# A change to a kernel

A Trainium2 kernel in raw Bass. Each change is traced through the code before it is run; then its result is given, and at the end why.

## The inputs

From the reference program:

~~~python
D_MODEL = 1024
BATCH = 1
SEQ = 512
DEPTH = 2
CHUNK = 64
Q_BLOCK = 128
D_FF = 2816
EPS = 1e-6
ROPE_BASE = 10000.0
ROPE_DIM = 32
MLA_HEADS = 8
MLA_Q_RANK = 256
MLA_KV_RANK = 128
MLA_NOPE = 64
MLA_ROPE = ROPE_DIM
MLA_V = 64
GLA_HEADS = 4
GLA_DK = 32
GLA_DV = 64
GLA_GATE_RANK = 16
GLA_TAU = 16.0
RET_HEADS = 4
RET_DK = ROPE_DIM
RET_DV = 64
MLA_WIDTH = MLA_HEADS * MLA_V
GLA_WIDTH = GLA_HEADS * GLA_DV
RET_WIDTH = RET_HEADS * RET_DV
MIX_WIDTH = MLA_WIDTH + GLA_WIDTH + RET_WIDTH
IN_SPLITS = (
    MLA_Q_RANK, MLA_KV_RANK, MLA_ROPE,
    GLA_HEADS * GLA_DK, GLA_HEADS * GLA_DK, GLA_WIDTH,
    GLA_GATE_RANK, GLA_WIDTH,
    RET_HEADS * RET_DK, RET_HEADS * RET_DK, RET_WIDTH,
    RET_WIDTH,
)
D_IN = sum(IN_SPLITS)
kernel_name = "hybrid_mla_gla_retention_macaron"
_drawn_inputs = setup_inputs
def setup_inputs(seed: int = 0) -> dict:
    key = jax.random.key(seed)
    ks = jax.random.split(key, 24)
    f32 = jnp.float32
    nrm = lambda k, shape, fan_in: jax.random.normal(k, shape, f32) * (fan_in ** -0.5)
    gain = lambda k, n: 1.0 + 0.02 * jax.random.normal(k, (DEPTH, n), f32)
    x = jax.random.normal(ks[0], (BATCH, SEQ, D_MODEL), f32)
    offset = jax.random.randint(ks[1], (BATCH, 1), 0, SEQ, dtype=jnp.int32)
    positions = offset + jnp.arange(SEQ, dtype=jnp.int32)[None, :]
    return {
        "x": x,
        "positions": positions,
        "ffn1_pre_g": gain(ks[2], D_MODEL),
        "ffn1_post_g": gain(ks[3], D_MODEL),
        "ffn1_w_gate": nrm(ks[4], (DEPTH, D_MODEL, D_FF), D_MODEL),
        "ffn1_w_up": nrm(ks[5], (DEPTH, D_MODEL, D_FF), D_MODEL),
        "ffn1_w_down": nrm(ks[6], (DEPTH, D_FF, D_MODEL), D_FF),
        "mix_pre_g": gain(ks[7], D_MODEL),
        "mix_post_g": gain(ks[8], D_MODEL),
        "w_in": nrm(ks[9], (DEPTH, D_MODEL, D_IN), D_MODEL),
        "mla_q_norm_g": gain(ks[10], MLA_Q_RANK),
        "mla_w_q_up": nrm(ks[11], (DEPTH, MLA_Q_RANK, MLA_HEADS * (MLA_NOPE + MLA_ROPE)), MLA_Q_RANK),
        "mla_kv_norm_g": gain(ks[12], MLA_KV_RANK),
        "mla_w_kv_up": nrm(ks[13], (DEPTH, MLA_KV_RANK, MLA_HEADS * (MLA_NOPE + MLA_V)), MLA_KV_RANK),
        "gla_w_gate_up": nrm(ks[14], (DEPTH, GLA_GATE_RANK, GLA_HEADS * GLA_DK), GLA_GATE_RANK),
        "gla_b_gate": 0.1 * jax.random.normal(ks[15], (DEPTH, GLA_HEADS * GLA_DK), f32),
        "gla_norm_g": gain(ks[16], GLA_DV),
        "ret_norm_g": gain(ks[17], RET_DV),
        "w_out": nrm(ks[18], (DEPTH, MIX_WIDTH, D_MODEL), MIX_WIDTH),
        "ffn2_pre_g": gain(ks[19], D_MODEL),
        "ffn2_post_g": gain(ks[20], D_MODEL),
        "ffn2_w_gate": nrm(ks[21], (DEPTH, D_MODEL, D_FF), D_MODEL),
        "ffn2_w_up": nrm(ks[22], (DEPTH, D_MODEL, D_FF), D_MODEL),
        "ffn2_w_down": nrm(ks[23], (DEPTH, D_FF, D_MODEL), D_FF),
    }
def setup_inputs(seed=0):
    import zlib
    import numpy as np
    out = dict(_drawn_inputs(seed))
    spreads = {}
    factors = {'mla_q_norm_g': 8.0,
     'mla_kv_norm_g': 7.035,
     'gla_norm_g': 14.664,
     'ret_norm_g': 15.744,
     'ffn2_pre_g': 3.818,
     'ffn2_post_g': 5.538}
    for name, (base, spread) in spreads.items():
        noise = np.random.default_rng([zlib.crc32(name.encode()), seed]).standard_normal(out[name].shape)
        drawn = base * np.exp(spread * noise) if base else spread * noise
        out[name] = __import__('jax').numpy.asarray(drawn.astype(out[name].dtype))
    for name, factor in factors.items():
        out[name] = (out[name] * factor).astype(out[name].dtype)
    return out
~~~

## The kernel

This version passes the check below. Parts that the changes do not touch are left out, as marked.

~~~python
from contextlib import ExitStack
import concourse.bass as bass
from concourse import mybir
ALU = mybir.AluOpType
ACT = mybir.ActivationFunctionType
F32 = mybir.dt.float32
F32R = mybir.dt.float32r
I32 = mybir.dt.int32
AX_X = mybir.AxisListType.X
P = 128
SEQ = 512
D = 1024
DT = D // P
DEPTH = 2
FF = 2816
FT = FF // P
CHUNK = 64
NCHUNK = SEQ // CHUNK
BLK = SEQ // P
EPS = 1e-6
TAU = 16.0
HEADS = 8
NOPE, ROPE, DV = 64, 32, 64
QK = NOPE + ROPE
QR, KVR = 256, 128
GH, DK = 4, 32
GV = GH * DV
# ... lines 28 to 33 left out
SLAB = 8 * P
STAGES = 3 * DEPTH
# ... lines 36 to 56 left out
BLOCK = KH * P
# ... lines 58 to 95 left out
def hybrid_trunk(nc, x_in, positions, stream, gains_in, norm_gains, w_q_up, w_kv_up, w_gate_up, b_gate, consts, out):
    ctx = ExitStack()
    with ctx:
# ... lines 99 to 101 left out
        def sem(name, times, before=0):
            made = ctx.enter_context(nc.semaphore(name))
            per_layer[made], ahead[made] = times, before
            return made
        def counter(layer):
            def due(semaphore, n):
                return layer * per_layer[semaphore] + n + ahead[semaphore]
            return due
        ps = ctx.enter_context(nc.psum_tensor("ps", [P, 8, 512], F32))
# ... lines 111 to 117 left out
        xH = sb("xH", [P, DT, SEQ], F32R)
        xL = sb("xL", [P, DT, SEQ], F32R)
        raw = sb("raw", [P, 2, 2 * SLAB])
        WH = sb("WH", [P, 2, 2 * SLAB], F32R)
        WL = sb("WL", [P, 2, 2 * SLAB], F32R)
# ... lines 123 to 140 left out
        rstd_f = sb("rstd_f", [P, BLK])
# ... lines 142 to 164 left out
        with ExitStack() as between:
            norm_g = sb("norm_g", [P, 2, D], F32, between)
            step = sb("step", [P, D], F32, between)
# ... lines 168 to 186 left out
        v_tok = sb("v_tok", [P, BLK, 2 * GV])
# ... lines 188 to 248 left out
        pair_done = sem("pair_done", 0)
# ... lines 250 to 252 left out
        row_landed = sem("row_landed", 0)
        row_spread = sem("row_spread", 0)
        norm_g_landed = sem("norm_g_landed", 0)
        start_ready = sem("start_ready", 0)
        f_ready = sem("f_ready", 0)
        sum_f_ready = sem("sum_f_ready", 0)
        mean_f_ready = sem("mean_f_ready", 0)
        rstd_f_ready = sem("rstd_f_ready", 0)
        x_ready = sem("x_ready", 0)
# ... lines 262 to 297 left out
        u2_ready = sem("u2_ready", 0)
        u3_ready = sem("u3_ready", 0)
        u4_ready = sem("u4_ready", 0)
        gate_sum_ready = sem("gate_sum_ready", 0)
        hH_ready = sem("hH_ready", 0)
# ... lines 303 to 314 stand in the diff
        rope_ready = sem("rope_ready", 1)
        latent_sq = sem("latent_sq", 3)
        latent_summed = sem("latent_summed", 1)
        latent_logged = sem("latent_logged", 1)
        latent_root = sem("latent_root", 2)
# ... lines 320 to 380 left out
        def _(sp):
            def load_pair(p):
                sp.dma_start(raw[:, p % 2, :], stream[p]).then_inc(landed[p % 2], 16)
            def load_norm_gains(k):
# ... lines 385 to 392 stand in the diff
            for b in range(2, BLK):
                sp.dma_start(x[:, b, :], x_in[:, b, :]).then_inc(x_landed[b], 16)
            load_pair(1)
            sp.dma_start(gains_all[:], gains_in.rearrange("l p g -> p l g")).then_inc(gains_landed, 16)
            for stage in range(STAGES):
                base, pairs = first_pair_of(stage), MIX_PAIRS if stage % 3 == 1 else FFN_PAIRS
                for p in range(base, base + pairs):
                    if p < 2:
                        continue
                    sp.wait_ge(wH_ready, p - 1)
                    sp.wait_ge(wL_ready, p - 1)
                    if p == base + FT + 6:
                        sp.wait_ge(pair_done, base + FT + 2)
                        load_norm_gains(stage + 1)
                    load_pair(p)
                if stage % 3 == 1:
                    sp.wait_ge(q_psum, HEADS * (stage // 3 + 1))
                    sp.wait_ge(k_psum, HEADS // 2 * (stage // 3 + 1))
# ... lines 411 to 419 stand in the diff
            pe.wait_ge(start_ready, 1)
            pe.wait_ge(row_landed, 16)
            for a in range(2):
                last = mm(ps[:, 6 + a, :], ones_row[0:1, :], norm_g[0:1, 1, a * SEQ:(a + 1) * SEQ], start=True, stop=True)
            last.then_inc(row_spread, 1)
            pe.wait_ge(ident_landed, 16)
            def three(dst, wh, wl, xh, xl, start, stop):
                mm(dst, wh, xh, start=start, stop=False)
                mm(dst, wh, xl, start=False, stop=False)
                return mm(dst, wl, xh, start=False, stop=stop)
# ... lines 430 to 432 left out
            def turn_block(stage, b):
                pe.wait_ge(xn_ready, BLK * stage + b + 1)
                for t in range(DT):
# ... lines 436 to 438 left out
            def half_pair(slot, banks, half, widths, middle):
                tok = slice(half * SEQ // 2, (half + 1) * SEQ // 2)
                for k in range(DT):
                    if k in middle:
                        turn_block(*middle[k])
                    for j in range(2):
                        at = j * SLAB + k * P
                        last = three(ps[0:widths[j], banks[j], tok], wH(slot)[:, at:at + widths[j]],
                                     wL(slot)[:, at:at + widths[j]], xH[:, k, tok], xL[:, k, tok],
                                     k == 0, k == DT - 1)
                return last
            def first_half(base):
                tok = slice(0, SEQ // 2)
                def part(w, xs, start, stop):
                    for k in range(DT):
                        for j in range(2):
                            at = j * SLAB + k * P
# ... lines 456 to 463 left out
            def enter(stage, base, widths=(P, P)):
# ... lines 465 to 468 left out
                else:
# ... lines 470 to 473 left out
                    lower.then_inc(pair_done, 1)
# ... lines 475 to 478 left out
                half_pair(2, (0, 1), 1, (P, P), {}).then_inc(pair_done, 1)
                half_pair(slot_of(stage, 1), (2, 3), 1, widths, {}).then_inc(pair_done, 1)
            for layer in range(DEPTH):
                due = counter(layer)
                def tiles_pair(p, slot, banks, middle=None):
                    wait_pair(p)
                    for k in range(DT):
                        if k == DT // 2 and middle is not None:
                            middle()
                        for j in range(2):
                            at = j * SLAB + k * P
# ... lines 490 to 492 left out
                def down_tile(slot, d, held, first, last_pair):
                    b, half = divmod(d, 2)
                    tok = slice(b * P, (b + 1) * P)
                    for j in range(2):
                        cols = slice(j * SLAB + half * SEQ, j * SLAB + (half + 1) * SEQ)
# ... lines 498 to 501 left out
                def down_pair(p, slot, held, first, order=range(2 * BLK), emptied=None):
# ... lines 503 to 507 left out
                    last.then_inc(pair_done, 1)
                def last_pairs(stage, p, slots, held):
                    for b in range(BLK):
                        for n in range(3):
# ... lines 512 to 515 left out
                            for d in (2 * b, 2 * b + 1):
                                last = down_tile(slots[n], d, held[n], False, n == 2)
                                if n == 2:
                                    last.then_inc(f_ready, 1)
                                elif d == 2 * BLK - 1:
                                    last.then_inc(pair_done, 1)
                def product(dst, slot, j, xh, xl):
                    for k in range(KH):
                        at = j * BLOCK + k * P
# ... lines 525 to 527 left out
                def seven(p, h_free, n, j, t_count):
# ... lines 529 to 534 left out
                    product(ps[:, b0, early], sums_at, 3, xH[:, 0:KH, early], xL[:, 0:KH, early]).then_inc(p1_done, 1)
# ... lines 536 to 544 left out
                    product(ps[:, b0 + 1, late], rest_at, 0, xH[:, KH:DT, late], xL[:, KH:DT, late]).then_inc(p3_done, 1)
                    pe.wait_ge(u3_ready, n + 1)
                    product(ps[:, b0 + 2, late], rest_at, 1, xH[:, KH:DT, early], xL[:, KH:DT, early]).then_inc(pair_done, 1)
# ... lines 548 to 560 left out
                        return [(held_h(TH, n)[:, a * SEQ:(a + 1) * SEQ], held_h(TL, n)[:, a * SEQ:(a + 1) * SEQ]) for a in range(2)]
                    down_pair(base + FT, 0, hidden(0), True, order=FFN_START, emptied=n0 + FT)
                    for n in range(1, 8):
                        down_pair(base + FT + n, n % 2, hidden(n), False)
                    last_pairs(stage, base + FT + 8, (0, 4, 3), (hidden(8), hidden(9), hidden(10)))
# ... lines 566 to 581 stand in the diff
                    pe.wait_ge(in_kept, due(in_kept, 2))
                    pair(3, (0, 1))
                    pe.wait_ge(in_kept, due(in_kept, 4))
                    pe.wait_ge(mix_landed, due(mix_landed, 16 * 7))
                    for b in range(BLK):
                        dst = ps[:, 7, b * P:(b + 1) * P]
# ... lines 588 to 608 stand in the diff
                        mm(ps[:, 7, :], rot, rk[:], start=True, stop=True).then_inc(rot_ready, 1)
                    pair(7, (2, 3), middle=rotate_rk)
                    pe.wait_ge(gate_silu, due(gate_silu, 2))
                    mm(ps[0:QK, 1, :], rot[NOPE:QK, 0:QK], krgg[NOPE:QK, :], start=True, stop=True).then_inc(rot_ready, 1)
                    pe.wait_ge(k_ready, due(k_ready, 3))
# ... lines 614 to 621 left out
                    def make_values(b):
                        tok = slice(b * P, (b + 1) * P)
                        three(ps[:, RING[b], :], ckvH[:, tok], ckvL[:, tok], wvH[:], wkvL[:, HEADS * NOPE:],
                              True, True).then_inc(vm_psum, 1)
                    def make_q(h):
# ... lines 627 to 636 left out
                        for k in range(2):
                            at = (k * HEADS + h) * P
                            last = three(ps[:, QK_BANK, :], WH[:, 0, at:at + P], WL[:, 0, at:at + P],
                                         mq_parts[:, k, :], mq_parts[:, 2 + k, :], k == 0, k == 1)
                        last.then_inc(q_psum, 1)
                    def make_k(i):
# ... lines 643 to 646 left out
                        cols = slice(2 * i * NOPE, (2 * i + 2) * NOPE)
# ... lines 648 to 676 left out
                    def linear_values(b):
                        pe.wait_ge(gr_ready, due(gr_ready, b + 1))
                        pe.wait_ge(low_kept, due(low_kept, b + 1))
                        for kind, (attn, state) in enumerate(((attn_g, s_gla), (attn_r, s_ret))):
                            for h in range(GH):
                                rows = slice(DV * (h % 2), DV * (h % 2 + 1))
                                at = (2 * kind + h // 2) * P
# ... lines 684 to 701 left out
                    def linear_spread(t):
# ... lines 703 to 705 left out
                        for c in range(BLK):
                            tok = slice(c * P, (c + 1) * P)
# ... lines 708 to 743 left out
                    def values(p):
# ... lines 745 to 754 left out
                    def spread_shares(i):
# ... lines 756 to 759 left out
                        for b in range(BLK):
                            tok = slice(b * P, (b + 1) * P)
# ... lines 762 to 818 left out
                    last.then_inc(pair_done, 1)
# ... lines 820 to 826 left out
        def _(act):
            af = nc.scalar.activation
            steps = [0]
            for layer in range(DEPTH):
# ... lines 831 to 835 left out
                def high(p, m, raw_slot, slot, done):
                    act.wait_ge(landed[raw_slot], 16 * (m + 1))
                    act.wait_ge(pair_done, done)
                    af(wH(slot), raw[:, raw_slot, :], ACT.Copy).then_inc(wH_ready, 1)
                def high_at(base, i):
                    high(base + i, (base + i) // 2, (base + i) % 2, i % 2, base + i - 1)
                def high_half(base, i, j):
                    act.wait_ge(landed[(base + i) % 2], 16 * ((base + i) // 2 + 1))
                    if i == IN_PAIRS:
                        act.wait_ge(pair_done, base + IN_PAIRS)
                    else:
                        act.wait_ge(q_psum, due(q_psum, HEADS))
                    half = slice(j * SLAB, (j + 1) * SLAB)
                    last = af(WH[:, (i + 1) % 2, half], raw[:, (base + i) % 2, half], ACT.Copy)
                    if j:
                        last.then_inc(wH_ready, 1)
                def high_next(stage, base, i):
# ... lines 853 to 855 left out
                    elif i == 0 and stage:
                        act.wait_ge(pair_done, first_pair_of(stage - 1) + FT)
                    elif stage:
                        act.wait_ge(f_ready, 2 * BLK * (stage - 1) + (1 if i == 1 else 2 * BLK))
                    af(wH(slot_of(stage, i)), raw[:, (base + i) % 2, :], ACT.Copy).then_inc(wH_ready, 1)
                def square_f(stage, b):
                    for d in (2 * b, 2 * b + 1):
                        act.wait_ge(f_ready, 2 * BLK * (stage - 1) + d + 1)
                        if b:
                            act.wait_ge(sum_f_ready, 2 * BLK * (stage - 1) + d - 1)
                        af(squares[:, 0, d % 2 * SEQ:(d % 2 + 1) * SEQ], ps[:, d, :], ACT.Square,
                           scale=1.0 / (32.0 * SHARES[(stage - 1) % 3]),
                           accum_out=sum_f[:, d:d + 1]).then_inc(sum_f_ready, 1)
                def square_x(stage, b):
                    if stage:
                        act.wait_ge(x_ready, BLK * (stage - 1) + b + 1)
# ... lines 872 to 877 left out
                def high_x(stage, b):
                    act.wait_ge(x_turned, BLK * stage + b + 1)
                    af(block_of(xH, b), turned_block(b), ACT.Copy).then_inc(xH_ready, 1)
                def enter(stage, base):
# ... lines 882 to 889 stand in the diff
                        high_next(0, base, 1)
                        high_x(0, 2)
                        high_x(0, 3)
                        high_next(0, base, 2)
                    else:
# ... lines 895 to 900 left out
                        high_x(stage, 0)
                        square_f(stage, 2)
                        square_x(stage, 2)
                        high_x(stage, 1)
# ... lines 905 to 907 left out
                        high_x(stage, 2)
                        high_x(stage, 3)
                def hidden(n, p, banks, first=False):
                    act.wait_ge(pair_done, p + 1)
                    if not first:
                        act.wait_ge(h_ready, n)
                    af(gate_sum[:], ps[:, banks[0], :], ACT.Silu).then_inc(silu_ready, 1)
                def high_t(t, made, count):
                    act.wait_ge(made, count)
                    af(TH[:, t], T[:, t], ACT.Copy).then_inc(tH_ready, 1)
                def high_sums(n, j, raw_slot, free, count):
                    act.wait_ge(free, count)
                    act.wait_ge(s2_made, n + 1)
                    slot = sums_slot(j)
                    af(wH(slot)[:, 0:3 * BLOCK], sums[:, 0:3].rearrange("p s i -> p (s i)"), ACT.Copy)
                    af(wH(slot)[:, 3 * BLOCK:4 * BLOCK], raw[:, raw_slot, 0:BLOCK], ACT.Copy).then_inc(sumsH_ready, 1)
                def high_rest(n, j, raw_slot, free, count):
                    act.wait_ge(free, count)
                    act.wait_ge(s4_made, n + 1)
                    slot = rest_slot(j)
                    af(wH(slot)[:, 0:BLOCK], sums[:, 3], ACT.Copy)
                    af(wH(slot)[:, BLOCK:3 * BLOCK], raw[:, raw_slot, BLOCK:3 * BLOCK], ACT.Copy).then_inc(wH_ready, 1)
                def split_high(f_stage, base, n):
# ... lines 931 to 933 left out
                    else:
                        act.wait_ge(pair_done, base + FT + n - 3)
                    af(held_h(TH, n), h[:, 2 * n:2 * n + 2, :].rearrange("p f i -> p (f i)"), ACT.Copy).then_inc(hH_ready, 1)
                def ffn(stage, f_stage, base):
                    n0, s0 = FT * f_stage, len(FAST) * f_stage
                    enter(stage, base)
                    for b in (2, 3):
                        act.wait_ge(xL_ready, BLK * stage + b + 1)
                        af(x_late[:, :, (b - 2) * P:(b - 1) * P], turned_block(b), ACT.Copy).then_inc(x_late_ready, 1)
# ... lines 943 to 951 left out
                    def fast(i, j, more=True):
                        f, n = ROUND_F * i + 3 + j, s0 + ROUND_F * i + j
                        act.wait_ge(p1_done, n + 1)
                        af(p1[:], ps[:, j % 2 * 4, 0:HALF], ACT.Copy).then_inc(p1_kept, 1)
# ... lines 956 to 980 left out
                def mixer(stage, base):
                    enter(stage, base)
                    act.wait_ge(f_ready, 2 * BLK * stage)
# ... lines 984 to 994 left out
                    act.wait_ge(sine_ready, due(sine_ready, 1))
                    af(sin[:], sin[:], ACT.Sin).then_inc(sine_ready, 1)
                    act.wait_ge(in_kept, due(in_kept, 3))
                    for j in range(2):
# ... lines 999 to 1013 stand in the diff
                    af(kf[:], kf[:], ACT.Ln, bias=1.0).then_inc(soft_ready, 1)
                    act.wait_ge(latent_summed, due(latent_summed, 1))
# ... lines 1016 to 1022 stand in the diff
                    for n in range(NCHUNK):
                        tok = slice(n * CHUNK, (n + 1) * CHUNK)
                        last = af(zg[:, tok], ps[:, 7, tok], ACT.Exp, bias=b_last[:, n:n + 1], scale=-1.0)
                    last.then_inc(exp_ready, 1)
# ... lines 1027 to 1030 left out
                    act.wait_ge(pair_done, base + 7)
                    act.wait_ge(mix_landed, due(mix_landed, 16 * 7))
                    af(WH[:, 0, :], wq[:].rearrange("p k c -> p (k c)"), ACT.Copy).then_inc(wqH_ready, 1)
                    for t in range(4):
                        if t == 2:
                            act.wait_ge(latent_ready, due(latent_ready, 2))
                            act.wait_ge(wqL_ready, due(wqL_ready, 1))
                            af(mq_parts[:, 0:2, :], mq[:], ACT.Copy).then_inc(mqH_ready, 1)
                            af(wvH[:], wkv[:, HEADS * NOPE:], ACT.Copy).then_inc(wkvH_ready, 1)
                            act.wait_ge(mqL_ready, due(mqL_ready, 1))
                            act.wait_ge(latent_ready, due(latent_ready, 3))
                            af(ckvH[:], ckv[:], ACT.Copy).then_inc(ckvH_ready, 1)
                            af(wkH[:], wkv[:, 0:HEADS * NOPE], ACT.Copy).then_inc(wkvH_ready, 1)
                        if t % 2 == 0:
                            act.wait_ge(pair_done, base + 7 + t // 2)
# ... lines 1046 to 1048 left out
                    af(kt_gla[:].rearrange("p b f -> p (b f)"), ps[:, 6, :], ACT.Copy).then_inc(kt_kept, 1)
                    act.wait_ge(kt_psum, due(kt_psum, 2))
                    af(kt_ret[:].rearrange("p b f -> p (b f)"), ps[:, 7, :], ACT.Copy).then_inc(kt_kept, 1)
                    def keep_q(h):
# ... lines 1053 to 1056 left out
                        af(q_of[h % 4][r, :], ps[r, QK_BANK, :], ACT.Copy).then_inc(q_kept, 1)
                    def keep_k(i):
# ... lines 1059 to 1061 left out
                        for h in (2 * i, 2 * i + 1):
                            r = nope_rows(h)
                            af(k_of[h % 4][r, :], ps[r, QK_BANK, :], ACT.Copy).then_inc(k_kept, 1)
# ... lines 1065 to 1074 left out
                    def keep_turn(m):
# ... lines 1076 to 1079 left out
                        af(p_of[m % 3][:, 0:width], ps[:, RING[m % 4], 0:width], ACT.Copy).then_inc(turn_kept, 1)
                    def keep_heads(i):
                        act.wait_ge(heads_scaled, due(heads_scaled, i + 1))
                        af(xH[:, i, :], head_out, ACT.Copy).then_inc(headsH_ready, 1)
                    def keep_shares(i):
# ... lines 1085 to 1089 left out
                        af(head_share, ps[:, QK_BANK, :], ACT.Copy).then_inc(share_kept, 1)
# ... lines 1091 to 1166 left out
        def _(dve):
            tt, ts, stt = nc.vector.tensor_tensor, nc.vector.tensor_scalar, nc.vector.scalar_tensor_tensor
# ... lines 1169 to 1173 left out
            for layer in range(DEPTH):
# ... lines 1175 to 1192 left out
                def average_f(stage, b):
                    share = SHARES[(stage - 1) % 3]
                    dve.wait_ge(sum_f_ready, 2 * BLK * (stage - 1) + 2 * b + 2)
                    stt(mean_f[:, b:b + 1], sum_f[:, 2 * b:2 * b + 1], EPS / (share * share), sum_f[:, 2 * b + 1:2 * b + 2],
                        ALU.add, ALU.add).then_inc(mean_f_ready, 1)
                def residual(stage, b):
                    if b == 0:
                        dve.wait_ge(norm_g_landed, 16 * min(2 * stage, 2 * STAGES - 1))
                    dve.wait_ge(rstd_f_ready, BLK * (stage - 1) + b + 1)
                    dve.wait_ge(x_ready, BLK * (stage - 1) + b)
                    link(stt(step[:].rearrange("p (a i) -> p a i", a=2), ps[:, 2 * b:2 * b + 2, :], rstd_f[:, b:b + 1],
                             norm_g[:, 0, :].rearrange("p (a i) -> p a i", a=2), ALU.mult, ALU.mult))
                    tt(x[:, b, :], x[:, b, :], step[:], ALU.add).then_inc(x_ready, 1)
# ... lines 1206 to 1277 left out
                def low_sums(n, j, raw_slot):
                    slot = sums_slot(j)
# ... lines 1280 to 1284 left out
                def low_rest(p, j, raw_slot):
                    slot = rest_slot(j)
# ... lines 1287 to 1294 left out
                def ffn(stage, f_stage, base):
# ... lines 1296 to 1308 left out
                    def fast(i, j, more=True):
# ... lines 1310 to 1324 left out
                        tt(u4[:], u2[:], ps[:, b0 + 3, early], ALU.add).then_inc(u4_ready, 1)
# ... lines 1326 to 1337 left out
                        dve.wait_ge(pair_done, base + f + 1)
                        tt(gate_sum[:, early], p1[:], ps[:, b0 + 2, late], ALU.add).then_inc(gate_sum_ready, 1)
                        dve.wait_ge(silu_ready, n0 + f + 1)
                        tt(h[:, f, :], gate_sum[:], up_sum[:], ALU.mult).then_inc(h_ready, 1)
# ... lines 1342 to 1356 left out
                def mixer(stage, base):
# ... lines 1358 to 1361 left out
                    def keep(bank, dst, r0=0, r1=P):
                        nc.vector.tensor_copy(dst[r0:r1], ps[r0:r1, bank, :]).then_inc(in_kept, 1)
                    dve.wait_ge(pair_done, base + 1)
                    keep(0, mq[:, 0, :])
                    keep(1, mq[:, 1, :])
                    dve.wait_ge(pair_done, base + 2)
# ... lines 1368 to 1371 left out
                    link(ts(sin[:], sin[:], inv_freq, None, ALU.mult))
                    link(ts(cos[:], sin[:], 1.0 / TWO_PI, ROUND, ALU.mult, ALU.add))
                    link(ts(cos[:], cos[:], ROUND, None, ALU.subtract))
                    for c in (C1, C2, C3):
                        link(stt(sin[:], cos[:], -c, sin[:], ALU.mult, ALU.add))
                    ts(sin[:], sin[:], 3.1415925, -3.1415925, ALU.min, ALU.max).then_inc(angle_ready, 1)
                    dve.wait_ge(pair_done, base + 3)
                    ts(gq, ps[:, 4, :], DK ** -0.5, None, ALU.mult).then_inc(in_kept, 1)
# ... lines 1380 to 1382 left out
                    link(tt(cos[:], cos[:], cos[:], ALU.mult))
                    ts(cos[:], cos[:], -2.0, 1.0, ALU.mult, ALU.add).then_inc(rope_ready, 1)
                    dve.wait_ge(pair_done, base + 4)
                    keep(0, rq)
                    keep(1, rk)
                    low_at(stage, base, 5)
                    dve.wait_ge(z_ready, due(z_ready, 1))
                    dve.wait_ge(soft_ready, due(soft_ready, 1))
                    stt(zg[:], ps[:, 7, :], 0.0, kf[:], ALU.min, ALU.subtract).then_inc(log_ready, 1)
# ... lines 1392 to 1397 stand in the diff
                        stt(mq[:, j, :], mq[:, j, :], gains_all[:, layer, G_Q + j:G_Q + j + 1], sq[:, 0, :], ALU.mult,
                            ALU.mult).then_inc(latent_ready, 1)
                    stt(ckv[:], ckv[:], gains_all[:, layer, G_KV:G_KV + 1], acc[:], ALU.mult, ALU.mult).then_inc(latent_ready, 1)
                    dve.wait_ge(exp_ready, due(exp_ready, 3))
                    tt(kf[:], gk[:], enb[:], ALU.mult).then_inc(k_ready, 1)
                    tt(kb[:], gk[:], eb[:], ALU.mult).then_inc(k_ready, 1)
                    tt(zg[:], zg[:], gk[:], ALU.mult).then_inc(k_ready, 1)
                    def turn(i, t, bank, r0, r1):
                        dve.wait_ge(rot_ready, due(rot_ready, i + 1))
                        tmp = prob[r0:r1, 0, :]
                        link(tt(t[r0:r1, :], t[r0:r1, :], cos[r0:r1, :], ALU.mult))
                        link(tt(tmp, ps[r0:r1, bank, :], sin[r0:r1, :], ALU.mult))
                        return tt(t[r0:r1, :], t[r0:r1, :], tmp, ALU.add)
                    dve.wait_ge(wqH_ready, due(wqH_ready, 1))
                    tt(WL[:, 0, :], wq[:].rearrange("p k c -> p (k c)"), WH[:, 0, :].bitcast(F32),
                       ALU.subtract).then_inc(wqL_ready, 1)
                    dve.wait_ge(mqH_ready, due(mqH_ready, 1))
                    tt(mq_parts[:, 2:4, :], mq[:], mq_parts[:, 0:2, :].bitcast(F32), ALU.subtract).then_inc(mqL_ready, 1)
# ... lines 1416 to 1418 left out
                    tt(ks_ret[:].rearrange("p (n i) -> p n i", n=NCHUNK), rk.rearrange("p (n i) -> p n i", n=NCHUNK),
                       k_dec.rearrange("p (o i) -> p o i", o=1).broadcast_to([P, NCHUNK, CHUNK]),
                       ALU.mult).then_inc(ret_ready, 1)
                    dve.wait_ge(ckvH_ready, due(ckvH_ready, 1))
                    tt(ckvL[:], ckv[:], ckvH[:].bitcast(F32), ALU.subtract).then_inc(ckvL_ready, 1)
                    link(turn(2, krgg, 1, NOPE, QK))
                    ts(cos[ROPE:NOPE, :], sin[ROPE:NOPE, :], sign[ROPE:NOPE, :], None, ALU.mult)
                    ts(cos[QK:P, :], sin[QK:P, :], sign[QK:P, :], None, ALU.mult).then_inc(kpe_ready, 1)
                    dve.wait_ge(kpe_ready, due(kpe_ready, 1))
                    def turn_q(h):
# ... lines 1429 to 1432 left out
                        tt(q_of[h % 4][r, :], ps[r, QK_BANK, :], cos[r, :], ALU.mult).then_inc(q_ready, 1)
                    def add_states(b):
                        dve.wait_ge(ds_ready, due(ds_ready, b + 1))
                        for c in range(2 if b < BLK - 1 else 1):
# ... lines 1437 to 1441 left out
                            else:
                                at = n * CHUNK + CHUNK - 1
# ... lines 1444 to 1489 left out
                    def linear(n):
# ... lines 1491 to 1498 left out
                        elif n == NORM_STEP + 2:
                            dve.wait_ge(col_ready, due(col_ready, 1))
                            ts(mean[:], ps[:, LIN_BANKS[0], 0:32], 1.0 / DV, EPS, ALU.mult, ALU.add).then_inc(mean_ready, 1)
# ... lines 1502 to 1509 left out
                    def tops(m):
# ... lines 1511 to 1515 left out
                        ts(minus_top[:, m % 4:m % 4 + 1], top[:, m % 4:m % 4 + 1], -(QK ** -0.5), None,
                           ALU.mult).then_inc(top_ready, 1)
# ... lines 1518 to 1525 left out
                    def scale_heads(i):
# ... lines 1527 to 1530 left out
                        tt(head_out, ps[:, OUT_BANK, :], head_share, ALU.mult).then_inc(heads_scaled, 1)
# ... lines 1532 to 1553 left out
                    scale_heads(HEADS // 2 - 1)
                    low_at(stage, base, IN_PAIRS + 2)
                    dve.wait_ge(headsL_ready, due(headsL_ready, HEADS // 2))
                    low_at(stage, base, IN_PAIRS + 3)
                ffn(3 * layer, 2 * layer, first_pair_of(3 * layer))
# ... lines 1559 to 1566 stand in the diff
            def inverse_root(ready, done, mean_of, to, stage, b):
                pool.wait_ge(ready, BLK * stage + b + 1)
                nc.gpsimd.tensor_tensor(to[:, b:b + 1], mean_of[:, b:b + 1], minus_half[:, 0:1], ALU.pow).then_inc(done, 1)
            def root_f(stage, b):
                inverse_root(mean_f_ready, rstd_f_ready, mean_f, rstd_f, stage - 1, b)
# ... lines 1572 to 1581 left out
            for layer in range(DEPTH):
# ... lines 1583 to 1587 left out
                def ffn(stage, f_stage, base):
                    s0 = len(FAST) * f_stage
                    def make_sums(i, j, first=False):
# ... lines 1591 to 1598 left out
                        sub(sums[:, 1], a21, a22, ALU.add).then_inc(s1_made, 1)
# ... lines 1600 to 1614 left out
                    nc.gpsimd.tensor_tensor(T[:, 3], T[:, 3], xL[:, KH:DT, 0:HALF].bitcast(F32),
                                            ALU.add).then_inc(t4_made, 1)
# ... lines 1617 to 1625 left out
                pool.wait_ge(pair_done, base + 2)
# ... lines 1627 to 1636 left out
                pool.wait_ge(pair_done, base + IN_PAIRS)
# ... lines 1638 to 1640 left out
                def queries(b):
                    if b >= 2:
                        pool.wait_ge(gr_used, due(gr_used, b - 1))
                    tok = slice(b * P, (b + 1) * P)
# ... lines 1645 to 1672 left out
                for t in range(4):
                    pool.wait_ge(o_normed, due(o_normed, t + 1))
                    nc.gpsimd.tensor_tensor(heads[:, t, :], heads[:, t, :], gates[t][:], ALU.mult).then_inc(o_gated, 1)
# ... lines 1676 to 1681 left out
            for b in range(BLK):
                root_f(STAGES, b)
def pack(np, inputs):
    def tiles(w):
        return w.reshape(DT, P, w.shape[1]).transpose(1, 0, 2).reshape(P, -1)
    def rows(w):
        return w.reshape(-1, 2, P, D).transpose(0, 2, 1, 3).reshape(-1, P, 2 * SLAB)
    blocks = []
    for l in range(DEPTH):
        def ffn(name):
            wg, wu, wd = (inputs[f"{name}_w_{k}"][l] for k in ("gate", "up", "down"))
            for f in range(FT):
                c = slice(f * P, (f + 1) * P)
                a, b = tiles(wg[:, c]), tiles(wu[:, c])
                if f in FAST:
                    b = np.concatenate([b[:, BLOCK:], b[:, :BLOCK]], 1)
                blocks.append(np.concatenate([a, b], 1)[None])
            blocks.append(rows(wd))
        ffn("ffn1")
        w = inputs["w_in"][l]
        at = np.cumsum([0, 256, 128, 32, 128, 128, 256, 16, 256, 128, 128, 256, 256])
        mq, mkv, mkr, gq, gk, gv, gg, gr, rq, rk, rv, rg = (int(a) for a in at[:-1])
        kr_gg = np.concatenate([w[:, mkr - NOPE:mkr + ROPE], w[:, gg:gg + GATE_RANK], np.zeros((D, P - QK - GATE_RANK), w.dtype)], 1)
# ... lines 1705 to 1712 stand in the diff
        ffn("ffn2")
    cols = [inputs[n].reshape(DEPTH, -1, P) for n in ("mla_q_norm_g", "mla_kv_norm_g")]
    cols += [np.concatenate([inputs[n]] * 2, 1)[:, None, :] for n in ("gla_norm_g", "ret_norm_g")]
    rows_of = [inputs["ffn1_pre_g"][0]]
# ... lines 1717 to 1721 left out
    swapped = np.concatenate([rope[..., ROPE // 2:], rope[..., :ROPE // 2]], 3)
    wide = np.concatenate([nope, rope, swapped], 3)
    wide[:, :, 1::2] = np.concatenate([rope, swapped, nope], 3)[:, :, 1::2]
    return {
        "x_in": inputs["x"][0].reshape(BLK, P, D).transpose(1, 0, 2),
        "positions": inputs["positions"].reshape(SEQ),
        "stream": np.concatenate(blocks, 0),
        "gains_in": np.concatenate(cols, 1).transpose(0, 2, 1),
        "norm_gains": np.stack(rows_of),
# ... lines 1731 to 1734 left out
        "consts": constants(np),
    }
def constants(np):
    c = np.zeros((P, CONSTS), np.float64)
    p, i = np.arange(P)[:, None], np.arange(P)[None, :]
    same = p // CHUNK == i // CHUNK
    c[:, C_ID:C_ID + P] = np.eye(P)
# ... lines 1742 to 1745 left out
    gamma = np.log1p(-np.exp2(-5.0 - np.arange(GH)))
# ... lines 1747 to 1773 left out
~~~

## The check

Each version is built for the chip and then run in the instruction-level simulator with its race detector on. The run must end, and the outputs must be finite and agree with the reference within bounds. A version can fail by a data race, a semaphore race, a deadlock, NaN or inf, wrong values, a read of memory that it has not written, or a refusal by the build. The simulator fills memory that was never written with NaN and refuses most reads of bytes that still belong to an earlier tile.

## Change 1, to the kernel above

~~~diff
--- before.py
+++ after.py
@@ -303,12 +303,15 @@
         hL_ready = sem("hL_ready", 0)
         dve_step = sem("dve_step", 0)
         act_step = sem("act_step", 0)
+        f_scaled = sem("f_scaled", 0)
+        x_final = sem("x_final", 0)
         out_stored = sem("out_stored", 0)
         pool_passed = sem("pool_passed", 0)
         dve_passed = sem("dve_passed", 0)
         mix_landed = sem("mix_landed", 16 * 7)
         in_kept = sem("in_kept", 8)
-        v_kept = sem("v_kept", 2)
+        v_kept = sem("v_kept", 1)
+        v_late_kept = sem("v_late_kept", 1)
         gate_silu = sem("gate_silu", 4)
         angle_ready = sem("angle_ready", 1)
         sine_ready = sem("sine_ready", 2)
@@ -385,8 +388,8 @@
                 for j, row in enumerate((2 * k, 2 * k + 1)):
                     if 1 < row < 2 * STAGES + 1:
                         sp.dma_start(norm_g[:, j, :], norm_gains[row].partition_broadcast(P)).then_inc(norm_g_landed, 16)
+            sp.dma_start(norm_g[0:1, 1, :], norm_gains[1:2]).then_inc(row_landed, 16)
             sp.dma_start(x[:, 0, :], x_in[:, 0, :]).then_inc(x_landed[0], 16)
-            sp.dma_start(norm_g[0:1, 1, :], norm_gains[1:2]).then_inc(row_landed, 16)
             sp.dma_start(ident[:], consts[:, C_ID:C_ID + P]).then_inc(ident_landed, 16)
             sp.dma_start(x[:, 1, :], x_in[:, 1, :]).then_inc(x_landed[1], 16)
             load_pair(0)
@@ -411,9 +414,11 @@
                     sp.wait_ge(share_spread, HEADS // 2 * (stage // 3 + 1))
                     load_norm_gains(stage + 1)
             for b in range(BLK):
-                sp.wait_ge(x_ready, BLK * (STAGES - 1) + b + 1)
-                sp.dma_start(out[:, b, :], x[:, b, :]).then_inc(out_stored, 16)
-            sp.wait_ge(out_stored, 16 * BLK)
+                for a in range(2):
+                    cols = slice(a * SEQ, (a + 1) * SEQ)
+                    sp.wait_ge(x_final, 2 * b + a + 1)
+                    sp.dma_start(out[:, b, cols], x[:, b, cols]).then_inc(out_stored, 16)
+            sp.wait_ge(out_stored, 16 * 2 * BLK)
         @block.tensor
         def _(pe):
             mm = nc.tensor.matmul
@@ -566,16 +571,17 @@
                 def mixer(stage, base):
                     def pair(i, banks, **kw):
                         tiles_pair(base + i, i % 2, banks, **kw)
-                    def values_pair(i, banks):
-                        s = i % 2
+                    def values_half(i):
+                        slot = i % 2
                         wait_pair(base + i)
                         for b in range(BLK):
-                            dst = ps[:, banks[b // 2], (b % 2) * GV:(b % 2 + 1) * GV]
-                            for k in range(DT):
-                                at, tok = k * GV, slice(b * P, (b + 1) * P)
-                                mm(dst, xH[:, k, tok], WH[:, s, at:at + GV], start=k == 0, stop=False)
-                                mm(dst, xH[:, k, tok], WL[:, s, at:at + GV], start=False, stop=False)
-                                last = mm(dst, xL[:, k, tok], WH[:, s, at:at + GV], start=False, stop=k == DT - 1)
+                            if i == 4 and b == 2:
+                                pe.wait_ge(in_kept, due(in_kept, 6))
+                            tok = slice(b * P, (b + 1) * P)
+                            for k in range(DT // 2):
+                                cols, t = slice(k * 2 * GV, (k + 1) * 2 * GV), (i - 4) * DT // 2 + k
+                                last = three(ps[:, 2 + b, :], xH[:, t, tok], xL[:, t, tok], WH[:, slot, cols], WL[:, slot, cols],
+                                             t == 0, t == DT - 1)
                         last.then_inc(pair_done, 1)
                     enter(stage, base, widths=(P, QK + GATE_RANK))
                     pair(2, (4, 5))
@@ -588,21 +594,21 @@
                         mm(dst, krgg[QK:QK + GATE_RANK, b * P:(b + 1) * P], wgu[QK:QK + GATE_RANK, :], start=True, stop=False)
                         last = mm(dst, ones_row[QK:QK + 1, :], bias[QK:QK + 1, :], start=False, stop=True)
                     last.then_inc(z_ready, 1)
-                    values_pair(4, (2, 3))
+                    values_half(4)
                     pe.wait_ge(latent_sq, due(latent_sq, 3))
                     pe.wait_ge(in_kept, due(in_kept, 8))
                     mm(ps[:, 6, :], ones_row[:], sq[:, 0, :], start=True, stop=False)
                     mm(ps[:, 6, :], ones_row[:], sq[:, 1, :], start=False, stop=True)
                     mm(ps[:, 0, :], ones_row[:], acc[:], start=True, stop=True).then_inc(latent_summed, 1)
-                    pe.wait_ge(in_kept, due(in_kept, 6))
-                    values_pair(5, (4, 5))
+                    values_half(5)
                     pe.wait_ge(log_ready, due(log_ready, 1))
                     for b in range(BLK):
                         last = mm(ps[:, 7, b * P:(b + 1) * P], zg[:, b * P:(b + 1) * P], tri, start=True, stop=True)
                     last.then_inc(cum_ready, 1)
                     pe.wait_ge(latent_logged, due(latent_logged, 1))
                     pair(6, (0, 1))
-                    pe.wait_ge(v_kept, due(v_kept, 2))
+                    pe.wait_ge(v_kept, due(v_kept, 1))
+                    pe.wait_ge(v_late_kept, due(v_late_kept, 1))
                     mm(ps[:, 5, :], rot, rq[:], start=True, stop=True).then_inc(rot_ready, 1)
                     def rotate_rk():
                         pe.wait_ge(exp_ready, due(exp_ready, 3))
@@ -882,8 +888,8 @@
                     if stage == 0:
                         square_x(0, 0)
                         square_x(0, 1)
+                        high_x(0, 0)
                         high_next(0, base, 0)
-                        high_x(0, 0)
                         high_x(0, 1)
                         square_x(0, 2)
                         square_x(0, 3)
@@ -999,15 +1005,7 @@
                         af(sq[:, j, :], mq[:, j, :], ACT.Square).then_inc(latent_sq, 1)
                     af(acc[:], ckv[:], ACT.Square).then_inc(latent_sq, 1)
                     high_at(base, 4)
-                    def keep_values(i):
-                        banks = (2, 3) if i == 0 else (4, 5)
-                        act.wait_ge(pair_done, base + 5 + i)
-                        for b in range(BLK):
-                            last = af(v_tok[:, b, i * GV:(i + 1) * GV],
-                                      ps[:, banks[b // 2], (b % 2) * GV:(b % 2 + 1) * GV], ACT.Copy)
-                        last.then_inc(v_kept, 1)
                     high_at(base, 5)
-                    keep_values(0)
                     act.wait_ge(z_ready, due(z_ready, 1))
                     link(af(kf[:], ps[:, 7, :], ACT.Abs))
                     link(af(kf[:], kf[:], ACT.Exp, scale=-1.0))
@@ -1016,7 +1014,10 @@
                     af(sq[:, 0, :], ps[:, 6, :], ACT.Ln, bias=eps_column[:], scale=1.0 / QR)
                     af(acc[:], ps[:, 0, :], ACT.Ln, bias=eps_column[:], scale=1.0 / KVR).then_inc(latent_logged, 1)
                     high_at(base, 6)
-                    keep_values(1)
+                    act.wait_ge(pair_done, base + 6)
+                    for b in range(2):
+                        last = af(v_tok[:, b, :], ps[:, 2 + b, :], ACT.Copy)
+                    last.then_inc(v_kept, 1)
                     act.wait_ge(b_last_ready, due(b_last_ready, 1))
                     af(eb[:], ps[:, 7, :], ACT.Exp).then_inc(exp_ready, 1)
                     af(enb[:], ps[:, 7, :], ACT.Exp, scale=-1.0).then_inc(exp_ready, 1)
@@ -1392,6 +1393,10 @@
                     low_at(stage, base, 6)
                     dve.wait_ge(cum_ready, due(cum_ready, 1))
                     nc.vector.tensor_copy(b_last[:], ps[:, 7, CHUNK - 1::CHUNK]).then_inc(b_last_ready, 1)
+                    dve.wait_ge(pair_done, base + 6)
+                    for b in range(2, BLK):
+                        last = nc.vector.tensor_copy(v_tok[:, b, :], ps[:, 2 + b, :])
+                    last.then_inc(v_late_kept, 1)
                     low_at(stage, base, 7)
                     dve.wait_ge(latent_root, due(latent_root, 2))
                     for j in range(2):
@@ -1559,8 +1564,21 @@
                 mixer(3 * layer + 1, first_pair_of(3 * layer + 1))
                 ffn(3 * layer + 2, 2 * layer + 1, first_pair_of(3 * layer + 2))
             for b in range(BLK):
+                f_count = 2 * BLK * (STAGES - 1) + 2 * b
+                if b == 0:
+                    dve.wait_ge(norm_g_landed, 16 * (2 * STAGES - 1))
+                for a in range(2):
+                    cols = slice(a * SEQ, (a + 1) * SEQ)
+                    dve.wait_ge(f_ready, f_count + a + 1)
+                    if b:
+                        dve.wait_ge(x_final, 2 * (b - 1) + a + 1)
+                    tt(step[:, cols], ps[:, 2 * b + a, :], norm_g[:, 0, cols], ALU.mult).then_inc(f_scaled, 1)
                 average_f(STAGES, b)
-                residual(STAGES, b)
+                dve.wait_ge(f_scaled, 2 * b + 2)
+                dve.wait_ge(rstd_f_ready, BLK * (STAGES - 1) + b + 1)
+                for a in range(2):
+                    cols = slice(a * SEQ, (a + 1) * SEQ)
+                    stt(x[:, b, cols], step[:, cols], rstd_f[:, b:b + 1], x[:, b, cols], ALU.mult, ALU.add).then_inc(x_final, 1)
         @block.gpsimd
         def _(pool):
             pool.wait_ge(start_ready, 1)
@@ -1705,8 +1723,9 @@
         for a, b in ((w[:, mq:mq + P], w[:, mq + P:mq + 2 * P]), (w[:, mkv:mkv + P], kr_gg),
                      (w[:, gq:gq + P], w[:, gk:gk + P]), (w[:, rq:rq + P], w[:, rk:rk + P])):
             blocks.append(np.concatenate([tiles(a), tiles(b)], 1)[None])
-        for a in (gv, rv):
-            blocks.append(tiles(w[:, a:a + GV])[None])
+        values = tiles(np.concatenate([w[:, gv:gv + GV], w[:, rv:rv + GV]], 1))
+        for a in range(2):
+            blocks.append(values[:, a * 2 * SLAB:(a + 1) * 2 * SLAB][None])
         for a in (gr, rg):
             blocks.append(np.concatenate([tiles(w[:, a:a + P]), tiles(w[:, a + P:a + 2 * P])], 1)[None])
         blocks.append(rows(inputs["w_out"][l]))
~~~

### Trace

1. Hunks in order.
 - Semaphores: `f_scaled` and `x_final` are new; `v_kept` goes from 2 to 1 per layer; `v_late_kept` is new.
 - SP start: the DMA of gain row 1 moves ahead of the load of x block 0.
 - SP end: eight half-block stores gated by `x_final`.
 - PE mixer: `values_half` replaces `values_pair`, accumulating in banks 2 to 5 over pairs 4 and 5; the wait on `in_kept` 6 moves inside it; two waits stand before `rot_ready`.
 - ACT enter, stage 0: `high_x(0, 0)` comes before `high_next(0, base, 0)`.
 - ACT mixer: `keep_values` goes; one copy of banks 2 and 3 to `v_tok` appears.
 - DVE mixer: a copy of banks 4 and 5 to `v_tok`.
 - DVE end: product with `norm_g` first, then rstd and x, in halves.
 - pack: the value blocks are cut by contraction tile.

2. Layout of the value weights. `tiles` of a [1024, 512] matrix gives [128, 4096], with tile t at columns 512t. The two cuts are 2 * SLAB = 2048 wide, the shape of the old blocks. In `values_half(4)`, k = 0..3 reads `slice(k * 2 * GV, (k + 1) * 2 * GV)`, that is 0:512 up to 1536:2048, with t = 0..3. For i = 5, t = 4..7. gv fills columns 0:256 and rv 256:512, which is where `i * GV` put them in `v_tok`. Values match.

3. Accumulation over two calls. `three` expands to xH·WH, xH·WL and xL·WH, with start only on t == 0 and stop only on t == 7. Each output is [128, 512] fp32, one bank. Do matmuls between the calls clear the bits? They write bank 6 (`sq`) and bank 0 (`acc`). By the Trainium skill's PSUM page a first matmul clears only its own bank, so banks 2 to 5 keep their partial sums.

4. Are banks 2 to 5 free when they are overwritten? Pair 1 used 2 and 3, and PE has waited `in_kept` 4. Pair 2 used 4 and 5. The DVE increments run 1, 2 for pair 0; then, in unprinted lines, presumably 3, 4 for pair 1; `gq` as 5; one more before `keep(0, rq)`. The new wait for 6 at b == 2 precedes the first write to bank 4. The old guard named the same count for those banks. DVE reaches 6 without needing pair 4 to finish, so PE cannot be held for ever here on the printed waits.

5. Evacuation. PE brings `pair_done` to base+6 after `values_half(5)`. ACT waits for base+6 and reads banks 2, 3; DVE waits for base+6 and reads banks 4, 5. Meanwhile PE writes banks 7, 0 and 1. Before bank 5 (`rot` times rq) and `pair(7, (2, 3))`, PE waits on both `v_kept` and `v_late_kept`, one increment each per layer. The writes to `v_tok` are disjoint blocks, 0 and 1 against 2 and 3. PE readers come later. A reader elsewhere that waits for `v_kept` 2 would be in lines left out; none is printed.

6. Does removing `keep_values(0)` drop an order that ACT needs? It waited for base+5; `high_at(base, 6)` waits for base+5 itself, and the Abs is covered by `z_ready`. DVE's new wait follows `cum_ready`, which PE signals after `values_half(5)`; it is already met. No cycle. Layer 1 writes to `v_tok` follow pair_done of that layer, after layer 0's PE reads. If `v_tok` overlays `step` or `norm_g`, this wait also comes after the turned blocks, hence after those uses in the entry.

7. ACT's swap at stage 0. `high_x(0, 0)` waits for `x_turned` 1, made by `turn_block` on PE. Can PE be waiting for pair 0 before that turn? PE's stage 0 entry (lines 465-468), and DVE's, are left out. The turn is needed before any product, and nothing printed makes it depend on WH. It stays a small open risk. The moved row DMA has its own semaphore, `row_landed`, and PE still waits 16.

8. End of the kernel, arithmetic and counts. `f_count` = 40 + 2b; `f_ready` gains 8 per stage, so block 0 waits 41 and 42, block 3 waits 47 and 48. `norm_g_landed` 176 is what `residual` used through min(12, 11). Step is f·g, then step·rstd + x, equal to the old form. For b = 1, `x_final` 1 and 2 are waited before `step` is overwritten; for b = 3, 5 and 6. `f_scaled` 2b+2 is waited before `step` is read. `rstd_f_ready` stays. SP waits 1..8 in turn and stores the matching half; the final 128 is the full total. The old `x_ready` 20 is reached on DVE transitively: ACT's `square_x` for stage 5 waits 20 and the last `f_ready` lies downstream.

9. The same section against ACT. `square_f(stage, b)` waits `f_ready` at 2·BLK·(stage-1)+d+1 and reads `ps[:, d, :]`. For the last stage and d = 0 that is 41, bank 0, all 128 partitions. ACT's final loop is left out and unchanged, but `average_f(STAGES, b)` waits `sum_f_ready`, which `square_f` alone is seen to increment. Formerly DVE read the bank in `residual` only after `rstd_f_ready`, which hangs on `mean_f_ready` and so on `sum_f_ready`: ACT's read was finished.

10. What orders them now? DVE's `tt(step[:, cols], ps[:, 2 * b + a, :], norm_g[:, 0, cols], ALU.mult)` waits only `norm_g_landed`, `f_ready` 41, and, for b above 0, `x_final`. ACT waits the same `f_ready` 41. `f_scaled` is waited by DVE alone; `sum_f_ready` is waited by DVE only afterwards, in `average_f`. So both engines are released by one increment and read bank 0 in the same quadrants together. Block 0, a = 1 repeats it on bank 1 at 42; block 1 on banks 2 and 3 has `x_final` behind it, but that orders ACT's block 1 read neither.

11. Does a pair of reads count? The Trainium skill's PSUM page says ScalarE read with VectorE read on one bank × quadrant raises `PSUM_COLLISION` and mostly returns wrong data, reads against reads included. The kernel itself fits this: ACT waits `xL_ready` before copying `turned_block(b)` to `x_late`, and waits `b_last_ready` before its Exp of bank 7 into `eb`, though neither input depends on the DVE result. Whether the simulator's detector reports a read against a read is the remaining doubt.

12. Weighing. The value path, packing and counts close. The first fault expected is the unordered ACT and DVE read of bank 0 in the final stage, a PSUM bank conflict, present because both wait on `f_ready` 41. The stage 0 swap is a lesser risk in unseen lines. If the detector ignores paired reads, the version would pass. The forecast is a data race by bank conflict.

Verdict before the run: it fails with a data race (chance of passing: 33 in 100).

### Result

The version failed with a data race.

~~~text
PsumBankConflict: PSUM bank conflict (core 0): Activation READ(ps) and the earlier DVE READ(ps) both use PSUM bank 0, partitions 0-31, and nothing orders them: the earlier instruction is DVE instruction #1613 and engine Activation is only synchronized with DVE instructions through #1612.
Prior Instruction I-14957 : DVE TensorTensor wait:S[f_ready]>=41 out=[dt.float32@step_set:[[1024, 128], [1, 512]]] in=[dt.float32@ps_set:[[4096, 128], [1, 512]], dt.float32@norm_g_set:[[2048, 128], [1, 512]]] op=AluOpType.mult  update:S[f_scaled]++1
Current Instruction I-11767 : ACT Activation wait:S[f_ready]>=41 out=[dt.float32@squares_set:[[2048, 128], [1, 512]], dt.float32@sum_f_set:[[8, 128], [1, 1]]] in=[dt.float32@ps_set:[[4096, 128], [1, 512]], 0, 0.0625, 0] func=ActivationFunctionType.Square  update:S[sum_f_ready]++1
~~~

## Trying a fix

Step 10 found this fault. DVE instruction #1613 is the `f_scaled` product, the Activation is `square_f` at d = 0, and both wait only `f_ready` 41 on bank 0. Waiting `sum_f_ready` per half before the product orders every such pair and keeps the early product.

~~~diff
--- before.py
+++ after.py
@@ -1570,5 +1570,5 @@
                 for a in range(2):
                     cols = slice(a * SEQ, (a + 1) * SEQ)
-                    dve.wait_ge(f_ready, f_count + a + 1)
+                    dve.wait_ge(sum_f_ready, f_count + a + 1)
                     if b:
                         dve.wait_ge(x_final, 2 * (b - 1) + a + 1)
~~~

`square_f` raises `sum_f_ready` to 41 to 48 in bank order, each after its own `f_ready` wait, so DVE reads a bank after both PE and ACT have finished there. `average_f` already waits the even counts, and nothing printed makes ACT wait for the product, so no cycle appears. The run had passed the mixers; remaining risk is a later hazard in the half-block x updates or stores, and wrong values, which are judged only at the end. Chance of passing: 89 in 100.

The patched version passed the check.

The run confirms that the `sum_f_ready` wait orders each final pair of reads for the checker; the patched version was not run on a chip. The patch cures the fault. It gives up the overlap of DVE's product with ACT's square on the same bank. DVE also waits `norm_g_landed` 176 before its first product, which does not order it against ACT. The counts 41 to 48 rest on ACT's left-out final loop.

## Why change 1 failed

The deciding rule stands in the Trainium skill's PSUM page: two engines on one bank and quadrant need an order, reads against reads included. Before the change `residual` had it through `rstd_f_ready`, which follows `mean_f_ready`, which follows `sum_f_ready`.

A chip would be exposed too: the page measured ScalarE-read with VectorE-read on one bank and quadrant raising `PSUM_COLLISION`, mostly with wrong data, when the accesses overlap.

The trace in hindsight. The forecast was right. Steps 9 to 11 decided it, and they hold. The result settles step 11's doubt, since the checker does report a read against a read. ACT's final loop was left out; the message's ACT instruction confirms its read. Step 4's increments 3 and 4 ("presumably"), step 5's unseen readers of `v_kept` and step 7's entry order rested on left-out lines. The patched version keeps those changes and passed, which settles them for the simulator only.

To carry over. When a change moves one engine's read of PSUM ahead of a wait, check every access by another engine to the same bank and quadrant, whatever count that access waits for. The removed delay may have been the only order between two reads, and read against read in one bank and quadrant still conflicts.
